# A change to a kernel

A Trainium2 kernel in raw Bass. Each change is traced through the code before it is run; then its result is given, and at the end why.

## The inputs

From the reference program:

~~~python
D_MODEL = 1024
BATCH = 1
SEQ = 512
DEPTH = 1
NSA_HEADS = 8
NSA_GROUPS = 2
HEADS_PER_GROUP = NSA_HEADS // NSA_GROUPS
HEAD_DIM = 64
NSA_WIDTH = NSA_HEADS * HEAD_DIM
KV_WIDTH = NSA_GROUPS * HEAD_DIM
CMP_BLOCK = 32
CMP_STRIDE = 16
CMP_HIDDEN = 256
SEL_BLOCK = 64
SEL_TOPK = 16
WINDOW = 512
Q_BLOCK = 64
ROPE_THETA = 10000.0
FORCED_SCORE = 1.0e4
NEG = -1.0e30
S5_WIDTH = D_MODEL // 2
S5_GROUP = 16
S5_GROUPS = S5_WIDTH // S5_GROUP
S5_STATE = 64
DT_MIN = 1.0e-3
DT_MAX = 1.0e-1
N_BRANCHES = 2
RMS_EPS = 1.0e-6
D_IN = NSA_WIDTH + 6 * KV_WIDTH + 3 * NSA_HEADS + NSA_WIDTH + 2 * S5_WIDTH + N_BRANCHES * D_MODEL
kernel_name = "hybrid_nsa_s5_gated_block"
~~~

The reference program's inputs, by name, type and shape:

~~~text
x: float32 [1, 512, 1024]
norm_g: float32 [1, 1024]
w_in: float32 [1, 1024, 4888]
cmp_pos_k: float32 [1, 32, 64]
cmp_pos_v: float32 [1, 32, 64]
cmp_w1_k: float32 [1, 2048, 256]
cmp_w2_k: float32 [1, 256, 64]
cmp_w1_v: float32 [1, 2048, 256]
cmp_w2_v: float32 [1, 256, 64]
s5_lam_re: float32 [1, 32, 64]
s5_lam_im: float32 [1, 32, 64]
s5_log_dt: float32 [1, 32]
s5_b_re: float32 [1, 32, 64, 16]
s5_b_im: float32 [1, 32, 64, 16]
s5_c_re: float32 [1, 32, 16, 64]
s5_c_im: float32 [1, 32, 16, 64]
s5_d: float32 [1, 512]
w_glu: float32 [1, 512, 512]
b_glu: float32 [1, 512]
w_proj_nsa: float32 [1, 512, 1024]
w_proj_s5: float32 [1, 512, 1024]
w_out: float32 [1, 1024, 1024]
final_g: float32 [1024]
~~~

## The kernel

This version passes the check below. Parts that the changes do not touch are left out, as marked.

~~~python
from contextlib import ExitStack
import concourse.bass as bass
from concourse import mybir
F32 = mybir.dt.float32
F32R = mybir.dt.float32r
ALU = mybir.AluOpType
ACT = mybir.ActivationFunctionType
AX_X = mybir.AxisListType.X
P = 128
T, D = 512, 1024
NT = T // P
KT = D // P
HEADS, GROUPS, DH = 8, 2, 64
HPG = HEADS // GROUPS
NC = 32
S5W = 512
SG, SC, SN = 32, 16, 64
CH = 4
NCH = T // CH
RUN, NRUN = 8, NCH // 8
RUN2 = 4
GP = SG // 2
EPS = 1.0e-6
BIG = 1.0e30
TWO_PI = 6.283185307179586
MAGIC = 12582912.0
PI_A, PI_B = 6.28125, 0.0019340515136718750
PI_C = TWO_PI - PI_A - PI_B
COL = dict(q=0, kc=512, vc=640, ksl=768, vsl=896, kwi=1024, vwi=1152, gl=1280, gn=1304, u=1816, gs=2328,
           mga=2840, mgb=3864)
VAL_N = 2 * P + 3 * HEADS
NRAW, NSPLIT = 3, 2
BLK = 1024
def weight_blocks():
    b = [(f"u{t}", 1) for t in range(4)] + [(f"q{t}", 1) for t in range(4)]
    b += [(n, 1) for n in ("ksl", "kwi", "kc", "vc", "val0", "val1", "val2")]
    b += [(f"w1k{i}", 0) for i in range(4)] + [(f"w1v{i}", 0) for i in range(4)]
    b += [(n, 1) for n in ("gs0", "gs1", "gs2", "gs3", "gn0", "gn1", "glu0", "gn2", "glu1", "gn3")]
    for dp in range(4):
        b += [(f"pb{dp}", 1), (f"mgb{2 * dp}", 1), (f"mgb{2 * dp + 1}", 1)]
        b += [(f"pa{dp}", 1), (f"mga{2 * dp}", 1), (f"mga{2 * dp + 1}", 1)]
    b += [(f"wo{q}_{h}", 1) for q in range(4) for h in range(2)]
    return b
F_LOW_AFTER = ["gn2", "glu1", "gn3", "pb0"]
O_LOW_AFTER = ["gn2", "gn3", "mgb0", "mgb1"]
def two_tiles(step, steps):
    k = steps.index(step)
    return 2 * k, 2 * k + 1
TILE_ORDER = (3, 1, 2, 0)
def attention_steps():
    return [(r, b, i) for r in range(HPG) for b in range(2) for i in TILE_ORDER]
VAL_KT = [(0, 3), (3, 6), (6, 8)]
FILL = dict(gn0=(0, 5), gn1=(6, 10), glu0=(12, 13), glu1=(14, 15), gn2=(16, 20), glu2=(21, 22), glu3=(23, 24), gn3=(26, 31))
def fill_pieces():
    at = {}
    for job, (s0, s1) in FILL.items():
        n = 4 if job[:3] == "glu" else KT
        cuts = [n * k // (s1 - s0 + 1) for k in range(s1 - s0 + 2)]
        for k in range(s1 - s0 + 1):
            at[s0 + k] = (job, cuts[k], cuts[k + 1])
    return at
D_TERM_AT, GELU_AT, Z_SPLIT_AT = (4, 5), (6, 8), (7, 9)
LAG = 3
def bank_plan():
    uses, reads, jobs = [0] * 8, [0] * 8, {}
    def use(job, bank, nreads=1, nfills=1):
        before = reads[bank]
        uses[bank] += nfills
        reads[bank] += nreads
        jobs[job] = (bank, before, uses[bank], reads[bank])
    ring = [0]
    def pj(job, nreads=1, banks=tuple(range(8))):
        use(job, banks[ring[0] % len(banks)], nreads)
        ring[0] += 1
    for kt in range(KT):
# ... lines 76 to 98 left out
    for n in ("HK", "HV", "HT"):
        pj(n)
    pj("KCMP", GROUPS)
    pj("VCMP", 4)
    for t in range(4):
        pj(f"gs{t}")
    for m in range(2):
        pj(f"SCC{m}", 2)
    for m in range(8):
        pj(f"Y{m}")
    for g in range(GROUPS):
        pj(f"PET{g}")
    NS = len(attention_steps())
    for s in range(NS + LAG):
        w = s - LAG
        if s < NS:
            for g in range(GROUPS):
                use(f"S{g}_{s}", 2 * (s % 2) + g)
        if w >= 0:
            for g in range(GROUPS):
                use(f"PT{g}_{w}", 4 + g)
            if w % 8 == 0:
                use(f"O{w // 8}", 6, nfills=0)
        for job in FILL:
            if s == FILL[job][1]:
                use(job, 7)
    ring[0] = 1
    for dp in range(4):
        for kind in ("B", "MB", "A", "MA"):
            for d in (2 * dp, 2 * dp + 1):
                pj(f"{kind}{d}")
    for q in range(4):
        for m in range(2):
            pj(f"W{q}_{m}")
    return jobs
def build_program(nc, a, out):
    blocks = weight_blocks()
    block_at = {n: k for k, (n, _) in enumerate(blocks)}
    split_at, k_split = {}, 0
    for n, split in blocks:
        if split:
            split_at[n] = k_split
            k_split += 1
    split_names = [n for n, s in blocks if s]
    steps = attention_steps()
    NS = len(steps)
    pieces = fill_pieces()
    J = bank_plan()
    ctx = ExitStack()
    with ctx:
        def sb(name, shape, dt=F32):
            return ctx.enter_context(nc.sbuf_tensor(name, shape, dt))
        def shared(name, size, *sets):
            made = {}
            for tensors in sets:
                with ExitStack() as once:
                    for n, shape, dt in tensors:
                        made[n] = once.enter_context(nc.sbuf_tensor(n, shape, dt))
            sb(name, [P, size])
            return made
# ... lines 159 to 163 left out
        m = shared("room_x", 4096,
                   [("x_sb", [P, NT, D], F32)],
                   [("u_perm", [P, 4, CH, NCH], F32), ("probT", [P, 4, T], F32)],
                   [("r_sb", [P, NT, D], F32)])
        x_sb, u_perm, probT, r_sb = (m[n] for n in ("x_sb", "u_perm", "probT", "r_sb"))
        qr = sb("qr", [P, HPG, T])
        m = shared("room_q", 2048, [("qn", [P, HPG, T], F32)], [("tmp", [P, 4, T], F32)])
        qn, tmp = m["qn"], m["tmp"]
        sg_nsa = tmp[:, 2:4, :]
        m = shared("room_k", 1024, [("bb", [P, 2, GP, SC], F32)], [("kr", [P, 2, T], F32)], [("gfin", [P, D], F32)])
        bb, kr, gfin = m["bb"], m["kr"], m["gfin"]
        m = shared("room_v", 1024, [("c_nat", [P, 2, 4, SN], F32)],
                   [("v_tok", [P, NT, 2, P], F32)])
        c_nat, v_tok = m["c_nat"], m["v_tok"]
# ... lines 178 to 192 left out
        b_rows, E, WT, prob, m_hi = m["b_rows"], (m["E_re"], m["E_nim"]), m["WT"], m["prob"], m["m_hi"]
# ... lines 194 to 211 left out
        KR, shift, hidn = m["KR"], m["shift"], m["hidn"]
        m = shared("room_6", 512, [("CS", [P, SG, SC], F32)], [("v_blk", [P, GROUPS, HPG * DH], F32)])
        CS, v_blk = m["CS"], m["v_blk"]
        causal = sb("causal", [P, T])
        ident = sb("ident", [P, P])
        CT = sb("CT", [P, 2, GP, SC])
        s5p = sb("s5p", [P, 15, GP])
# ... lines 219 to 221 left out
        pw = sb("pw", [P, 2, CH, GP])
        pq = sb("pq", [P, 2, RUN, GP])
        ps = sb("ps", [P, 2, RUN2, GP])
        pwt = sb("pwt", [P, 2, CH, GP])
        hid = sb("hid", [P, 2, 2, GROUPS * NC])
        w2 = sb("w2", [P, 2, 2, DH])
        kcT = sb("kcT", [P, GROUPS, NC])
        cmask = sb("cmask", [P, 2, NT, NC])
        gate = sb("gate", [P, NT, HEADS, 3])
        nmax_c = sb("nmax_c", [P, NT, HEADS])
        den_c = sb("den_c", [P, NT, HEADS])
        coef_c = sb("coef_c", [P, NT, HEADS])
        nmax = sb("nmax", [P, NS, GROUPS])
        den = sb("den", [P, NS, GROUPS])
        coef = sb("coef", [P, NS, GROUPS])
        g_in = sb("g_in", [P, KT])
        half_bias = sb("half_bias", [P, 4])
        rms = sb("rms", [P, 6, NT])
        ssq4 = sb("ssq4", [P, NT, 4])
        bank = [ctx.enter_context(nc.psum_tensor(f"bank{i}", [P, 512], F32)) for i in range(8)]
        def sem(name):
            return ctx.enter_context(nc.semaphore(name))
        filled = [sem(f"bank{i}_filled") for i in range(8)]
        drained = [sem(f"bank{i}_drained") for i in range(8)]
        x_in = [sem(f"x{i}_in") for i in range(NT)]
        ident_in, consts_in, rows_in, dt_row_in, dt_spread, b_in, c_in, cmp_in, x_again, gfin_in, g_in_loaded = (sem(n) for n in (
            "ident_in", "consts_in", "rows_in", "dt_row_in", "dt_spread", "b_in", "c_in", "cmp_in", "x_again", "gfin_in", "g_in_loaded"))
# ... lines 249 to 258 left out
        qr_done, kr_done, gate_done, flat_zero, vz_done = (sem(n) for n in (
            "q_roped", "k_roped", "gates_done", "flat_zeroed", "v_blk_zeroed"))
        cs_done, ce_done, cm_done, e_done, p_done, pv_done = (sem(n) for n in (
            "cmp_shifted", "cmp_exp", "cmp_masked", "exp_done", "prob_done", "pv_done"))
        bias_done, th_done, f_split, oT_split, m_split, r_done, fin_sq, fin_var, fin_sqrt, rg_done, root_done, stored = (sem(n) for n in (
            "half_bias_done", "tanh_done", "f_split", "oT_split", "merged_split", "residual_done", "final_squares", "final_variance",
# ... lines 265 to 270 left out
        u_scr = nc.dram_tensor("u_scratch", (S5W, CH, NCH), F32, kind="Internal").ap()
        y_scr = nc.dram_tensor("y_scratch", (S5W, CH, NCH), F32, kind="Internal").ap()
        def bk(job):
            return bank[J[job][0]]
        def open_bank(eng, job):
            b, before, _, _ = J[job]
            if before:
                eng.wait_ge(drained[b], before)
        def fill(ins, job):
            ins.then_inc(filled[J[job][0]], 1)
        def wait_fill(eng, job):
            b, _, fills, _ = J[job]
            eng.wait_ge(filled[b], fills)
        def drain(ins, job):
            ins.then_inc(drained[J[job][0]], 1)
        def wait_drained(eng, job):
            b, _, _, reads = J[job]
            eng.wait_ge(drained[b], reads)
# ... lines 289 to 305 left out
        def wait_used(eng, name):
            if last_job(name) is None:
                eng.wait_ge(part_used, part_at[name])
            else:
                wait_fill(eng, last_job(name))
        raw_count, count = {}, [0] * NRAW
        for k, (n, _) in enumerate(blocks):
            count[k % NRAW] += 32 if n[:3] == "val" or n[:2] in ("gn", "pa") else 16
            raw_count[n] = count[k % NRAW]
        def slot(name):
            return split_at[name] % NSPLIT
# ... lines 317 to 338 left out
        def view(buf, s, dims):
            return buf[:, s, 0:dims[0] * dims[1]].rearrange("p (k n) -> p k n", n=dims[1])
        def wdims(name):
            return block_source(name)[1]
# ... lines 343 to 345 left out
        def _(sp):
            for i in range(NT):
                sp.dma_start(x_sb[:, i, :], a["x"][0, P * i:P * i + P, :]).then_inc(x_in[i], 16)
            def u_to_scratch():
                for t in range(4):
                    wait_drained(sp, f"u{t}")
                    sp.dma_start(u_scr[P * t:P * t + P], u_perm[:, t]).then_inc(u_out, 16)
            def u_from_scratch():
                sp.wait_ge(u_out, 64)
                for m in range(4):
                    wait_drained(sp, f"WT{m}")
                wait_drained(sp, "KR")
                by_pos = u_scr.rearrange("(q r c) s k -> r s c q k", r=2, c=SC)
                for par in range(2):
                    for e in range(CH):
                        row = SN * par + SC * e
                        sp.dma_start(U_sh[row:row + SC], by_pos[par, CH - 1 - e]).then_inc(u_in, 16)
            def y_through_scratch():
                for m in range(8):
                    wait_drained(sp, f"Y{m}")
                by_pos = y_scr.rearrange("(q r c) s k -> r s c q k", r=2, c=SC)
                for par in range(2):
                    for j in range(CH):
                        row = SN * par + SC * j
                        sp.dma_start(by_pos[par, j], Y_sb[row:row + SC]).then_inc(y_out, 16)
                sp.wait_ge(y_out, 16 * 2 * CH)
                sp.dma_start(yT[:, :, :], y_scr.rearrange("(t p) s k -> p t (s k)", p=P)).then_inc(y_in, 16)
            def load(dst, src, s):
                sp.dma_start(dst, src).then_inc(s, 16)
            def small_loads():
                for r, n in enumerate(("s5_c_re", "s5_c_im")):
                    load(c_nat[:, r], a[n][0].rearrange("g c p -> (g c) p").rearrange("(t q) p -> q t p", q=P), c_in)
                load(shift[:, :, :], a["shift"], consts_in)
                load(rope[:, :, :], a["rope"], consts_in)
                load(causal[:, :], a["causal"], consts_in)
                load(cmask[:, :, :, :], a["cmask"], consts_in)
                for r, n in enumerate("kv"):
                    load(w2[:, r], a["cmp_w2_" + n][0].rearrange("(h p) d -> p h d", p=P), cmp_in)
            for k, (name, split) in enumerate(blocks):
# ... lines 385 to 397 left out
                elif name[:2] == "gn":
                    c = COL["gn"] + DH * int(name[2])
                    w = a["w_in"][0].rearrange("(kt p) n -> p kt n", p=P)
                    for g in range(GROUPS):
                        sp.dma_start(dst[:, :, DH * g:DH * g + DH],
                                     w[:, :, c + HPG * DH * g:c + HPG * DH * g + DH]).then_inc(full, 16)
                elif name[:2] == "pa":
                    c = 256 * int(name[2])
                    for g in range(GROUPS):
                        w = a["w_proj_nsa"][0, HPG * DH * g:HPG * DH * g + HPG * DH, c:c + 256]
                        sp.dma_start(dst[DH * g:DH * g + DH], w.rearrange("(r d) n -> d r n", d=DH)).then_inc(full, 16)
                else:
                    sp.dma_start(dst, src).then_inc(full, 16)
# ... lines 411 to 425 left out
        def _(pl):
# ... lines 427 to 431 left out
            nc.gpsimd.memset(flat_v[:, :, :, NC - 1:NC], 0.0).then_inc(flat_zero, 1)
            def low_part(lo, whole, hi, tiles, ready, signal):
                for t in tiles:
                    pl.wait_ge(ready, t + 1)
                    nc.gpsimd.tensor_tensor(lo[:, t, :], whole[:, t, :], hi[:, t, :].bitcast(F32),
                                            ALU.subtract).then_inc(signal, 1)
# ... lines 438 to 456 left out
        def _(ac):
            ac.dma_start(ident[:, :], a["ident"]).then_inc(ident_in, 16)
            ac.dma_start(dt_in[0:GP, :], a["s5_log_dt"][0].rearrange("(q r) -> q r", r=2)).then_inc(dt_row_in, 16)
            for r, n in enumerate(("s5_lam_re", "s5_lam_im")):
# ... lines 461 to 468 left out
            def split_hi(j):
                name = split_names[j]
                dims, k = wdims(name), block_at[name]
                ac.wait_ge(raw_full[k % NRAW], raw_count[name])
                if j >= NSPLIT:
                    wait_used(ac, split_names[j - NSPLIT])
                nc.scalar.activation(view(w_hi, j % NSPLIT, dims), view(raw, k % NRAW, dims), ACT.Copy)\
                    .then_inc(hi_done, 1)
            def after(name):
                if split_at[name] + NSPLIT < len(split_names):
                    split_hi(split_at[name] + NSPLIT)
            def evacuate(job, dst, src, func=ACT.Copy, **kw):
                wait_fill(ac, job)
                drain(nc.scalar.activation(dst, src, func, **kw), job)
            ac.wait_ge(ident_in, 16)
            nc.scalar.activation(rms[:, 5, 0:2], ident[:, 0:2], ACT.Sqrt)
            for i in range(NT + 1):
                if i < NT:
                    ac.wait_ge(x_in[i], 16)
                    junk = (qr, qn)[i // 2][:, 2 * (i % 2):2 * (i % 2) + 2, :].rearrange("p a b -> p (a b)")
                    nc.scalar.activation(junk, x_sb[:, i, :], ACT.Square, accum_out=rms[:, 0, i:i + 1]).then_inc(ssq_done, 1)
                if i > 0:
                    ac.wait_ge(var_done, i)
# ... lines 492 to 499 left out
            wait_drained(ac, "PAR")
            nc.scalar.activation(s5p[:, 0, :], pcol[:, 2 * GP:3 * GP], ACT.Exp).then_inc(s5_dt, 1)
            ac.wait_ge(s5_arg, 1)
            nc.scalar.activation(s5p[:, 3, :], s5p[:, 1, :], ACT.Exp).then_inc(s5_act, 1)
            nc.scalar.activation(s5p[:, 4, :], s5p[:, 2, :], ACT.Sin).then_inc(s5_act, 1)
            nc.scalar.activation(s5p[:, 5, :], s5p[:, 2, :], ACT.Sin, scale=0.5).then_inc(s5_act, 1)
            for t in range(4):
                evacuate(f"u{t}", u_perm[:, t].rearrange("p s (j m) -> p s j m", m=NRUN),
# ... lines 508 to 539 left out
            for g in range(GROUPS):
                rows = slice(DH * g, DH * g + DH)
                evacuate("KCMP", kcT[rows, g, :], bk("KCMP")[rows, 0:NC])
            ac.wait_ge(kr_done, 2)
            for t in range(4):
                evacuate(f"gs{t}", sg_s5[:, t, :], bk(f"gs{t}")[:, :], ACT.Silu)
                after(f"gs{t}")
            for m in range(2):
                ac.wait_ge(cs_done, m + 1)
                e = e_cmp[:, 2 * m:2 * m + 2]
                nc.scalar.activation(e, e, ACT.Exp, scale=-1.0).then_inc(ce_done, 1)
            for m in range(8):
                evacuate(f"Y{m}", Y_sb[:, 2 * m:2 * m + 2, :].rearrange("p a b -> p (a b)"), bk(f"Y{m}")[:, 0:2 * NCH])
# ... lines 553 to 555 left out
            def tanh_free(user):
                if tanh_user[0]:
                    wait_drained(ac, tanh_user[0])
                tanh_user[0] = user
            def fill_part(job):
                kind, t = job[:-1], int(job[-1])
                wait_fill(ac, job)
                tanh_free(job)
                bias = half_bias[:, t:t + 1] if kind == "glu" else 0.0
                nc.scalar.activation(tmp[:, 0, :], bk(job)[:, :], ACT.Tanh, scale=0.5, bias=bias).then_inc(th_done, 1)
                if kind != "glu":
                    after(job)
                elif t % 2:
                    after(f"glu{t // 2}")
            def copy_probs(w):
                n = P * (steps[w][2] + 1)
                if w >= 2:
                    ac.wait_ge(pv_done, 2 * (w - 1))
                evacuate(f"PT1_{w}", probT[:, 2 * (w % 2) + 1, 0:n], bk(f"PT1_{w}")[:, 0:n])
            ac.wait_ge(bias_done, 1)
            for s in range(NS + LAG):
                w = s - LAG
                if w >= 0:
                    copy_probs(w)
                if s < NS:
                    n = P * (steps[s][2] + 1)
                    for g in range(GROUPS):
                        wait_drained(ac, f"S{g}_{s}")
                        pi = prob[:, s % 4, g, 0:n]
                        nc.scalar.activation(pi, pi, ACT.Exp, scale=-1.0, bias=nmax[:, s, g:g + 1],
                                             accum_out=den[:, s, g:g + 1]).then_inc(e_done, 1)
                if s in GELU_AT:
                    for t in two_tiles(s, GELU_AT):
                        ac.wait_ge(yd_done, t + 1)
                        nc.scalar.activation(z[:, t, :].rearrange("p (m j s) -> p s j m", s=CH, j=RUN),
                                             yT[:, t, :].rearrange("p (s j m) -> p s j m", j=RUN, m=NRUN),
                                             ACT.Gelu_apprx_tanh).then_inc(z_done, 1)
                if s in pieces and s == FILL[pieces[s][0]][1]:
                    fill_part(pieces[s][0])
            for dp in range(4):
                for kind, user in (("MB", "B"), ("MA", "A")):
                    for d in (2 * dp, 2 * dp + 1):
                        if d % 2 == 0:
                            after(f"p{user.lower()}{dp}")
                        wait_fill(ac, f"{kind}{d}")
                        tanh_free(f"{user}{d}")
                        drain(nc.scalar.activation(tmp[:, 0, :], bk(f"{kind}{d}")[:, :], ACT.Tanh, scale=0.5), f"{kind}{d}")
                        after(f"mg{user.lower()}{d}")
            nc.scalar.activation(rms[:, 5, 2:4], ident[:, 0:2], ACT.Sqrt)
            for q in range(4):
                after(f"wo{q}_0")
                after(f"wo{q}_1")
                for m in range(2):
                    for i in (2 * m, 2 * m + 1):
                        ac.wait_ge(r_done, 2 * q + m + 1)
                        junk = (qr, z)[q // 2][:, 2 * (q % 2) + m, 256 * (i % 2):256 * (i % 2) + 256]
                        nc.scalar.activation(junk, r_sb[:, i, 256 * q:256 * q + 256], ACT.Square,
                                             accum_out=ssq4[:, i, q:q + 1]).then_inc(fin_sq, 1)
                    if q == 3:
                        ac.wait_ge(fin_var, m + 1)
                        two = slice(2 * m, 2 * m + 2)
                        nc.scalar.activation(rms[:, 2, two], rms[:, 1, two], ACT.Sqrt).then_inc(fin_sqrt, 1)
            for m in range(2):
                i = 2 * m + 1
                ac.wait_ge(rg_done, 4 + m)
                ac.wait_ge(root_done, m + 1)
                nc.scalar.activation(r_sb[:, i, :], r_sb[:, i, :], ACT.Copy, scale=rms[:, 3, i:i + 1]).then_inc(y_ready[i], 1)
        @block.tensor
        def _(pe):
            def mm3(dst, w, x, first, last):
                nc.tensor.matmul(dst, w[0], x[1], start=first, stop=False, skip_group_check=True)
                nc.tensor.matmul(dst, w[1], x[0], start=False, stop=False, skip_group_check=True)
                return nc.tensor.matmul(dst, w[0], x[0], start=False, stop=last, skip_group_check=True)
            def weights(name):
                pe.wait_ge(lo_done, split_at[name] + 1)
                dims = wdims(name)
                return [view(w, slot(name), dims) for w in (w_hi, w_lo)]
            def hT(kt, cols=slice(0, T)):
                return hT_hi[:, kt, cols], hT_lo[:, kt, cols]
            def channel_major(job, name, wait_hT=False, kts=(0, KT)):
                w = weights(name)
                if kts[0] == 0:
                    open_bank(pe, job)
                for kt in range(*kts):
                    if wait_hT:
                        wait_drained(pe, f"xT{kt}")
                    ins = mm3(bk(job)[:, :], [v[:, kt, :] for v in w], hT(kt), kt == 0, kt == KT - 1)
                if kts[1] == KT:
                    fill(ins, job)
            def half_block(job, name, x, cols, kts=(0, 4)):
                w = weights(name)
                if kts[0] == 0:
                    open_bank(pe, job)
                for kt in range(*kts):
                    ins = mm3(bk(job)[:, :], [v[:, kt, cols:cols + P] for v in w], [v[:, kt, :] for v in x], kt == 0, kt == 3)
                if kts[1] == 4:
                    fill(ins, job)
            def four_transposes(job, sources):
                open_bank(pe, job)
                for n, src in enumerate(sources):
                    ins = nc.tensor.transpose(bk(job)[:, P * n:P * n + P], src, ident[:, :])
                fill(ins, job)
# ... lines 658 to 670 left out
            fill(ins, "PAR")
            channel_major("u0", "u0", wait_hT=True)
            pe.wait_ge(b_in, 16 * 2)
            open_bank(pe, "B")
# ... lines 675 to 782 left out
            for m in range(2):
                open_bank(pe, f"SCC{m}")
                for ii in range(2):
                    i = 2 * m + ii
                    for r in range(HPG):
                        c = (ii * HPG + r) * GROUPS * NC
                        ins = nc.tensor.matmul(bk(f"SCC{m}")[:, c:c + GROUPS * NC], qn[:, r, P * i:P * i + P],
                                               kcT[:, :, :].rearrange("p g c -> p (g c)"), start=True, stop=True,
                                               skip_group_check=True)
                fill(ins, f"SCC{m}")
            wait_drained(pe, "TT0")
            wait_drained(pe, "TT1")
            pe.wait_ge(scan_done, 1)
            pe.wait_ge(e_built, 1)
            for m in range(8):
                open_bank(pe, f"Y{m}")
                for k in range(2):
                    gp = 2 * m + k
                    halves = [(slice(SN * par, SN * par + SN), bk(f"Y{m}")[SN * par:SN * par + SN, NCH * k:NCH * k + NCH])
                              for par in range(2)]
                    for rows, dst in halves:
                        nc.tensor.matmul(dst, TT[rows, gp].rearrange("p j c -> p (j c)"), U_sh[rows, gp, :],
                                         start=True, stop=False, skip_group_check=True)
                    for ri in range(2):
                        for rows, dst in halves:
                            ins = nc.tensor.matmul(dst, E[ri][rows, gp].rearrange("p j c -> p (j c)"),
                                                   X[rows, ri, gp, 0:RUN, :].rearrange("p j m -> p (j m)"), start=False, stop=(ri == 1),
                                                   skip_group_check=True)
                fill(ins, f"Y{m}")
            pe.wait_ge(cm_done, 1)
            for g in range(GROUPS):
                four_transposes(f"PET{g}", [e_cmp[:, i, HPG * g:HPG * g + HPG, :].rearrange("p h c -> p (h c)")
                                            for i in range(NT)])
            wait_drained(pe, "VCMP")
            def scores(s):
                r, b, i = steps[s]
                for g in range(GROUPS):
                    open_bank(pe, f"S{g}_{s}")
                for g in range(GROUPS):
                    rows = slice(DH * g, DH * g + DH)
                    ins = nc.tensor.matmul(bk(f"S{g}_{s}")[:, 0:P * (i + 1)], qr[rows, r, P * i:P * i + P],
                                           kr[rows, b, 0:P * (i + 1)], start=True, stop=True, skip_group_check=True)
                    fill(ins, f"S{g}_{s}")
            def transposes(w):
                i = steps[w][2]
                for g in range(GROUPS):
                    job = f"PT{g}_{w}"
                    pe.wait_ge(p_done, 2 * w + g + 1)
                    open_bank(pe, job)
                    for kt in range(i + 1):
                        ins = nc.tensor.transpose(bk(job)[:, P * kt:P * kt + P], prob[:, w % 4, g, P * kt:P * kt + P], ident[:, :])
                    fill(ins, job)
            def weighted_values(w):
                r, b, i = steps[w]
                o = bk(f"O{r}")
                if w % 8 == 0:
                    open_bank(pe, f"O{r}")
                    for g in range(GROUPS):
                        wait_drained(pe, f"PET{g}")
                        nc.tensor.matmul(o[DH * g:DH * g + DH, :], v_blk[:, g, DH * r:DH * r + DH],
                                         peT[:, g].rearrange("p i q -> p (i q)"), start=True, stop=False, skip_group_check=True)
                for g in range(GROUPS):
                    wait_drained(pe, f"PT{g}_{w}")
                for kt in range(i + 1):
                    for g in range(GROUPS):
                        ins = nc.tensor.matmul(o[DH * g:DH * g + DH, P * i:P * i + P], v_tok[:, kt, b, DH * g:DH * g + DH],
                                               probT[:, 2 * (w % 2) + g, P * kt:P * kt + P], start=False, stop=(kt == i),
                                               skip_group_check=True)
                        if kt == i:
                            ins.then_inc(pv_done, 1)
            pe.wait_ge(qr_done, 8)
            pe.wait_ge(kr_done, 2)
            for i in range(NT):
                wait_drained(pe, f"V{i}")
            for s in range(NS + LAG):
                w = s - LAG
                if w >= 0:
                    transposes(w)
                if s < NS:
                    scores(s)
                if s in pieces:
                    job, k0, k1 = pieces[s]
                    kind, t = job[:-1], int(job[-1])
                    if kind == "glu":
                        pe.wait_ge(z_split, 4)
                        half_block(job, f"glu{t // 2}", (z_hi, z_lo), P * (t % 2), (k0, k1))
                    else:
                        channel_major(job, job, kts=(k0, k1))
                if w >= 0:
                    weighted_values(w)
            for dp in range(4):
                pe.wait_ge(f_split, 4)
                for d in (2 * dp, 2 * dp + 1):
                    half_block(f"B{d}", f"pb{dp}", (f_hi, f_lo), P * (d % 2))
                for d in (2 * dp, 2 * dp + 1):
                    channel_major(f"MB{d}", f"mgb{d}")
                pe.wait_ge(oT_split, 4)
                for d in (2 * dp, 2 * dp + 1):
                    half_block(f"A{d}", f"pa{dp}", (oT_hi, oT_lo), P * (d % 2))
                for d in (2 * dp, 2 * dp + 1):
                    channel_major(f"MA{d}", f"mga{d}")
            for q in range(4):
                for h in range(2):
                    w = weights(f"wo{q}_{h}")
                    for m in range(2):
# ... lines 888 to 890 left out
                        for ii in range(2):
                            i = 2 * m + ii
                            for kk in range(4):
                                kt = 4 * h + kk
                                pe.wait_ge(m_split, kt + 1) if q == 0 and m == 0 and ii == 0 else None
                                x = [v[:, kt, P * i:P * i + P] for v in (m_hi, m_lo)]
                                ins = mm3(bk(job)[:, 256 * ii:256 * ii + 256], x, [v[:, kk, :] for v in w],
                                          kt == 0 and ii == 0, kt == KT - 1)
                        if h == 1:
                            fill(ins, job)
                    if h == 0:
                        ins.then_inc(part_used, 1)
        @block.vector
        def _(ve):
            V = nc.vector
            chain = [0]
            def link(ins):
                chain[0] += 1
                ins.then_inc(dve, 1)
                ve.wait_ge(dve, chain[0])
            def tt(o, x, y, op):
                link(V.tensor_tensor(o, x, y, op))
            def ts(o, x, s1, s2, op0, op1=None):
                link(V.tensor_scalar(o, x, s1, s2, op0, op1) if op1 is not None else V.tensor_scalar(o, x, s1, None, op0))
            def stt(o, x, s, y, op0, op1):
                link(V.scalar_tensor_tensor(out=o, in0=x, scalar=s, in1=y, op0=op0, op1=op1))
            MUL, ADD, SUB = ALU.mult, ALU.add, ALU.subtract
            def variance(signal, i0, i1):
                V.tensor_scalar(rms[:, 1, i0:i1], rms[:, 0, i0:i1], 1.0 / D, EPS, MUL, ADD).then_inc(signal, 1)
            def inverse_root(signal_sqrt, count, i0, i1, signal):
                var, root, inv, t = (rms[:, n, i0:i1] for n in (1, 2, 3, 4))
                ve.wait_ge(signal_sqrt, count)
                link(V.reciprocal(inv, root))
                tt(t, inv, inv, MUL)
                tt(t, t, var, MUL)
                ts(t, t, -0.5, 1.5, MUL, ADD)
                V.tensor_tensor(inv, inv, t, MUL).then_inc(signal, 1)
                ve.wait_ge(signal, count)
# ... lines 929 to 951 left out
            stt(ARG, N, -PI_C, ARG, MUL, ADD)
            V.tensor_scalar(ARG, ARG, 3.1415925, -3.1415925, ALU.min, ALU.max).then_inc(s5_arg, 1)
            for r in range(2):
                wait_fill(ve, f"CT{r}")
# ... lines 956 to 979 left out
            def per_channel(v):
                return v.unsqueeze(2).broadcast_to((P, GP, SC))
# ... lines 982 to 1005 left out
            def products(n, re, im, cross):
                shape = (P, GP, n, SC)
                pr, pi = (pw[:, r, 0:n].rearrange("p k q -> p q k").unsqueeze(3).broadcast_to(shape) for r in range(2))
                xr, xi = (v.unsqueeze(2).broadcast_to(shape) for v in (re, im))
                pa, pb = pr_a[:, :, 0:n, :], pr_b[:, :, 0:n, :]
                link(V.tensor_tensor(pa, pr, xi if cross else xr, MUL))
                link(V.tensor_tensor(pb, pi, xr if cross else xi, MUL))
                return pa, pb
# ... lines 1014 to 1029 left out
            for t in range(4):
# ... lines 1031 to 1042 left out
                for half in range(2):
                    r = 2 * (t % 2) + half
                    V.tensor_tensor(qr[dst, r, :], qr[dst, r, :], swapped[dst, r, :], ADD).then_inc(qr_done, 1)
            ve.wait_ge(qr_done, 8)
            for b, job in enumerate(("ksl", "kwi")):
# ... lines 1048 to 1053 left out
                wait_drained(ve, job)
                V.tensor_tensor(kr[:, b, :], kr[:, b, :], swapped[:, b, :], ADD).then_inc(kr_done, 1)
            powers(pq, pw[:, 0, CH - 1], pw[:, 1, CH - 1], RUN)
            powers(ps, pq[:, 0, RUN - 1], pq[:, 1, RUN - 1], RUN2)
# ... lines 1058 to 1070 left out
            for m in range(8):
                wait_drained(ve, f"S{m}")
            def per_group(v, width):
                return v.unsqueeze(1).unsqueeze(3).broadcast_to((P, 2, GP, width))
            def step(dst, src, power, width):
                n = 2 * GP * width
                ta, tb = (t[:, 0:n].rearrange("p (r b c) -> p r b c", r=2, b=GP) for t in (sx_a, sx_b))
                tt(ta, src, per_group(power[0], width), MUL)
                tt(tb, src, per_group(power[1], width), MUL)
                tt(dst, dst, ta, ADD)
                tt(dst[:, 0], dst[:, 0], tb[:, 1], SUB)
                tt(dst[:, 1], dst[:, 1], tb[:, 0], ADD)
# ... lines 1083 to 1116 left out
            for i in range(NT):
                wait_drained(ve, f"V{i}")
            V.tensor_scalar(gate[:, :, :, :], gate[:, :, :, :], 1.0, None, ADD).then_inc(gate_done, 1)
            ve.wait_ge(vz_done, 1)
            wait_fill(ve, "VCMP")
# ... lines 1122 to 1139 left out
            for m in range(2):
                tiles = slice(2 * m, 2 * m + 2)
                e = e_cmp[:, tiles]
                ve.wait_ge(ce_done, m + 1)
                tt(e, e, cmask[:, 0, tiles].unsqueeze(2).broadcast_to((P, 2, HEADS, NC)), MUL)
                link(V.tensor_reduce(den_c[:, tiles], e, AX_X, ALU.add))
            ve.wait_ge(gate_done, 1)
            ts(den_c[:, :, :], den_c[:, :, :], 1.0e-30, None, ALU.max)
            link(V.reciprocal(coef_c[:, :, :], den_c[:, :, :]))
            tt(coef_c[:, :, :], coef_c[:, :, :], gate[:, :, :, 0], MUL)
            V.tensor_tensor(e_cmp[:, :, :, :], e_cmp[:, :, :, :],
                            coef_c[:, :, :].unsqueeze(3).broadcast_to((P, NT, HEADS, NC)), MUL).then_inc(cm_done, 1)
            def fill_part(n, job):
                kind, t = job[:-1], int(job[-1])
                ve.wait_ge(th_done, n + 1)
                if job == "glu0":
                    ve.wait_ge(z_split, 4)
                if kind == "glu":
                    drain(V.scalar_tensor_tensor(out=z[:, t, :], in0=tmp[:, 0, :], scalar=1.0, in1=z[:, t, :],
                                                 op0=ADD, op1=MUL), job)
                    wait_drained(ve, job)
                    wait_drained(ve, f"gs{t}")
                    stt(z[:, t, :], z[:, t, :], 2.0, sg_s5[:, t, :], MUL, MUL)
                    V.tensor_copy(f_hi[:, t, :], z[:, t, :]).then_inc(fhi_done, 1)
                else:
                    drain(V.scalar_tensor_tensor(out=sg_nsa[:, t % 2, :], in0=tmp[:, 0, :], scalar=1.0, in1=bk(job)[:, :],
                                                 op0=ADD, op1=MUL), job)
            def gate_pair(c):
                job = f"O{c}"
                ve.wait_ge(pv_done, 16 * (c + 1))
                wait_drained(ve, f"gn{c}")
                if c > 0:
                    ve.wait_ge(oT_split, c)
                drain(V.tensor_tensor(tmp[:, 1, :], bk(job)[:, :], sg_nsa[:, c % 2, :], MUL), job)
                wait_drained(ve, job)
                V.tensor_copy(oT_hi[:, c, :], tmp[:, 1, :]).then_inc(ohi_done, 1)
            for m in range(8):
                wait_fill(ve, f"Y{m}")
            ve.wait_ge(kr_done, 2)
            fills = 0
            def masked(s, g):
                n, job = P * (steps[s][2] + 1), f"S{g}_{s}"
                wait_fill(ve, job)
                drain(V.tensor_tensor_reduce(prob[:, s % 4, g, 0:n], bk(job)[:, 0:n], causal[:, T - n:T], 1.0,
                                             3.0e38, ADD, ALU.min, nmax[:, s, g:g + 1]), job)
            def copy_probs(w):
                n = P * (steps[w][2] + 1)
                wait_fill(ve, f"PT0_{w}")
                if w >= 2:
                    ve.wait_ge(pv_done, 2 * (w - 1))
                drain(V.tensor_copy(probT[:, 2 * (w % 2), 0:n], bk(f"PT0_{w}")[:, 0:n]), f"PT0_{w}")
            def normalise(s):
                r, b, i = steps[s]
                ve.wait_ge(e_done, 2 * s + 2)
                link(V.reciprocal(coef[:, s, :], den[:, s, :]))
                for g in range(GROUPS):
                    pi = prob[:, s % 4, g, 0:P * (i + 1)]
                    V.tensor_scalar(pi, pi, coef[:, s, g:g + 1], gate[:, i, HPG * g + r, 1 + b:2 + b], MUL, MUL)\
                     .then_inc(p_done, 1)
            for s in range(NS + LAG):
                w = s - LAG
                if w >= 0:
                    copy_probs(w)
                if s >= 11 and s % 8 == 3:
                    gate_pair(s // 8 - 1)
                if s - 1 in pieces and s - 1 == FILL[pieces[s - 1][0]][1]:
                    fill_part(fills, pieces[s - 1][0])
                    fills += 1
                if s < NS:
                    if s >= 4:
                        wait_fill(ve, f"PT1_{s - 4}")
                    for g in range(GROUPS):
                        masked(s, g)
                if 1 <= s <= NS:
                    normalise(s - 1)
                if s in D_TERM_AT:
                    ve.wait_ge(y_in, 16)
                    for t in two_tiles(s, D_TERM_AT):
                        V.scalar_tensor_tensor(out=yT[:, t, :], in0=u_perm[:, t].rearrange("p s k -> p (s k)"),
                                               scalar=d_col[:, t:t + 1], in1=yT[:, t, :], op0=MUL, op1=ADD)\
                         .then_inc(yd_done, 1)
                if s in Z_SPLIT_AT:
                    for t in two_tiles(s, Z_SPLIT_AT):
                        ve.wait_ge(z_done, t + 1)
                        V.tensor_copy(z_hi[:, t, :], z[:, t, :]).then_inc(zhi_done, 1)
            gate_pair(HEADS // 2 - 1)
            ve.wait_ge(oT_split, HEADS // 2)
            for dp in range(4):
                for d in (2 * dp, 2 * dp + 1):
                    wait_drained(ve, f"MB{d}")
                    wait_fill(ve, f"B{d}")
                    drain(V.scalar_tensor_tensor(out=tmp[:, 1 + d % 2, :], in0=tmp[:, 0, :], scalar=1.0,
                                                 in1=bk(f"B{d}")[:, :], op0=ADD, op1=MUL), f"B{d}")
                for d in (2 * dp, 2 * dp + 1):
# ... lines 1234 to 1245 left out
            def residual(q, m):
                job = f"W{q}_{m}"
                wait_fill(ve, job)
                r2 = r_sb[:, 2 * m:2 * m + 2, 256 * q:256 * q + 256]
                V.scalar_tensor_tensor(out=r2, in0=bk(job)[:, :].rearrange("p (i c) -> p i c", i=2), scalar=0.125,
                                       in1=r2, op0=MUL, op1=ADD).then_inc(r_done, 1)
            def times_gain(q, tiles):
                r = r_sb[:, tiles, 256 * q:256 * q + 256]
                n = tiles.stop - tiles.start
                V.tensor_tensor(r, r, gfin[:, 256 * q:256 * q + 256].unsqueeze(1).broadcast_to((P, n, 256)), MUL)\
                 .then_inc(rg_done, 1)
# ... lines 1257 to 1274 left out
def shape_constants():
# ... lines 1276 to 1281 left out
    cos2, sin2 = np.tile(cos, (4, 1)), np.tile(np.concatenate([sin, -sin]), (2, 1))
    rope = np.stack([cos2 * f(-0.125), sin2 * f(-0.125), cos2, sin2], axis=1)
    causal = np.zeros((P, T), f)
# ... lines 1285 to 1294 left out
_INS = ["x", "norm_g", "w_in", "cmp_pos_k", "cmp_pos_v", "cmp_w1_k", "cmp_w2_k", "cmp_w1_v", "cmp_w2_v", "s5_lam_re",
        "s5_lam_im", "s5_log_dt", "s5_b_re", "s5_b_im", "s5_c_re", "s5_c_im", "s5_d", "w_glu", "b_glu", "w_proj_nsa",
        "w_proj_s5", "w_out", "final_g"]
def kernel(**inputs):
# ... lines 1299 to 1304 left out
    for name, v in given.items():
        v = np.ascontiguousarray(v)
        arrays[f"in_{name}"] = v
        args[name] = nc.dram_tensor(f"in_{name}", v.shape, mybir.dt.from_np(v.dtype), kind="ExternalInput").ap()
    out = nc.dram_tensor("out_0", (1, T, D), F32, kind="ExternalOutput").ap()
# ... lines 1310 to 1313 left out
~~~

## The check

Each version is built for the chip and then run in the instruction-level simulator with its race detector on. The run must end, and the outputs must be finite and agree with the reference within bounds. A version can fail by a data race, a semaphore race, a deadlock, NaN or inf, wrong values, a read of memory that it has not written, or a refusal by the build. The simulator fills memory that was never written with NaN and refuses most reads of bytes that still belong to an earlier tile.

## Change 1, to the kernel above

~~~diff
--- before.py
+++ after.py
@@ -46,11 +46,15 @@
 def two_tiles(step, steps):
     k = steps.index(step)
     return 2 * k, 2 * k + 1
-TILE_ORDER = (3, 1, 2, 0)
+TILE_SETS = ((3,), (0, 1), (2,))
 def attention_steps():
-    return [(r, b, i) for r in range(HPG) for b in range(2) for i in TILE_ORDER]
+    return [(r, b, tiles) for r in range(HPG) for b in range(2) for tiles in TILE_SETS]
+def width(tiles):
+    return sum(P * (i + 1) for i in tiles)
+def tile_offsets(tiles):
+    return [(i, width(tiles[:k])) for k, i in enumerate(tiles)]
 VAL_KT = [(0, 3), (3, 6), (6, 8)]
-FILL = dict(gn0=(0, 5), gn1=(6, 10), glu0=(12, 13), glu1=(14, 15), gn2=(16, 20), glu2=(21, 22), glu3=(23, 24), gn3=(26, 31))
+FILL = dict(gn0=(0, 3), gn1=(5, 8), glu0=(10, 11), glu1=(12, 13), gn2=(15, 18), glu2=(19, 20), glu3=(21, 22), gn3=(24, 26))
 def fill_pieces():
     at = {}
     for job, (s0, s1) in FILL.items():
@@ -59,7 +63,7 @@
         for k in range(s1 - s0 + 1):
             at[s0 + k] = (job, cuts[k], cuts[k + 1])
     return at
-D_TERM_AT, GELU_AT, Z_SPLIT_AT = (4, 5), (6, 8), (7, 9)
+D_TERM_AT, GELU_AT, Z_SPLIT_AT = (4, 5), (5, 6), (6, 7)
 LAG = 3
 def bank_plan():
     uses, reads, jobs = [0] * 8, [0] * 8, {}
@@ -108,17 +112,18 @@
         pj(f"Y{m}")
     for g in range(GROUPS):
         pj(f"PET{g}")
-    NS = len(attention_steps())
-    for s in range(NS + LAG):
+    steps = attention_steps()
+    NS = len(steps)
+    for s in range(NS + LAG + 1):
         w = s - LAG
         if s < NS:
             for g in range(GROUPS):
-                use(f"S{g}_{s}", 2 * (s % 2) + g)
-        if w >= 0:
+                use(f"S{g}_{s}", 2 * (s % 2) + g, len(steps[s][2]))
+        if 0 <= w < NS:
             for g in range(GROUPS):
                 use(f"PT{g}_{w}", 4 + g)
-            if w % 8 == 0:
-                use(f"O{w // 8}", 6, nfills=0)
+        if w >= 1 and (w - 1) % 6 == 0:
+            use(f"O{(w - 1) // 6}", 6, nfills=0)
         for job in FILL:
             if s == FILL[job][1]:
                 use(job, 7)
@@ -143,6 +148,7 @@
     steps = attention_steps()
     NS = len(steps)
     pieces = fill_pieces()
+    rows_before = [2 * sum(len(t) for _, _, t in steps[:s]) for s in range(NS + 1)]
     J = bank_plan()
     ctx = ExitStack()
     with ctx:
@@ -231,9 +237,9 @@
         nmax_c = sb("nmax_c", [P, NT, HEADS])
         den_c = sb("den_c", [P, NT, HEADS])
         coef_c = sb("coef_c", [P, NT, HEADS])
-        nmax = sb("nmax", [P, NS, GROUPS])
-        den = sb("den", [P, NS, GROUPS])
-        coef = sb("coef", [P, NS, GROUPS])
+        nmax = sb("nmax", [P, 4, GROUPS, 2])
+        den = sb("den", [P, 4, GROUPS, 2])
+        coef = sb("coef", [P, 4, GROUPS, 2])
         g_in = sb("g_in", [P, KT])
         half_bias = sb("half_bias", [P, 4])
         rms = sb("rms", [P, 6, NT])
@@ -568,22 +574,22 @@
                 elif t % 2:
                     after(f"glu{t // 2}")
             def copy_probs(w):
-                n = P * (steps[w][2] + 1)
+                n = width(steps[w][2])
                 if w >= 2:
                     ac.wait_ge(pv_done, 2 * (w - 1))
                 evacuate(f"PT1_{w}", probT[:, 2 * (w % 2) + 1, 0:n], bk(f"PT1_{w}")[:, 0:n])
             ac.wait_ge(bias_done, 1)
-            for s in range(NS + LAG):
+            for s in range(NS + LAG + 1):
                 w = s - LAG
-                if w >= 0:
+                if 0 <= w < NS:
                     copy_probs(w)
                 if s < NS:
-                    n = P * (steps[s][2] + 1)
                     for g in range(GROUPS):
                         wait_drained(ac, f"S{g}_{s}")
-                        pi = prob[:, s % 4, g, 0:n]
-                        nc.scalar.activation(pi, pi, ACT.Exp, scale=-1.0, bias=nmax[:, s, g:g + 1],
-                                             accum_out=den[:, s, g:g + 1]).then_inc(e_done, 1)
+                        for k, (i, c) in enumerate(tile_offsets(steps[s][2])):
+                            pi = prob[:, s % 4, g, c:c + P * (i + 1)]
+                            nc.scalar.activation(pi, pi, ACT.Exp, scale=-1.0, bias=nmax[:, s % 4, g, k:k + 1],
+                                                 accum_out=den[:, s % 4, g, k:k + 1]).then_inc(e_done, 1)
                 if s in GELU_AT:
                     for t in two_tiles(s, GELU_AT):
                         ac.wait_ge(yd_done, t + 1)
@@ -815,27 +821,36 @@
                                             for i in range(NT)])
             wait_drained(pe, "VCMP")
             def scores(s):
-                r, b, i = steps[s]
+                r, b, tiles = steps[s]
                 for g in range(GROUPS):
                     open_bank(pe, f"S{g}_{s}")
-                for g in range(GROUPS):
-                    rows = slice(DH * g, DH * g + DH)
-                    ins = nc.tensor.matmul(bk(f"S{g}_{s}")[:, 0:P * (i + 1)], qr[rows, r, P * i:P * i + P],
-                                           kr[rows, b, 0:P * (i + 1)], start=True, stop=True, skip_group_check=True)
-                    fill(ins, f"S{g}_{s}")
+                for i, c in tile_offsets(tiles):
+                    n = P * (i + 1)
+                    for g in range(GROUPS):
+                        rows = slice(DH * g, DH * g + DH)
+                        ins = nc.tensor.matmul(bk(f"S{g}_{s}")[:, c:c + n], qr[rows, r, P * i:P * i + P],
+                                               kr[rows, b, 0:n], start=True, stop=True, skip_group_check=True)
+                        if i == tiles[-1]:
+                            fill(ins, f"S{g}_{s}")
+            def blocks_of(tiles):
+                return [(kt, [(i, c) for i, c in tile_offsets(tiles) if i >= kt]) for kt in range(tiles[-1] + 1)]
             def transposes(w):
-                i = steps[w][2]
+                tiles = steps[w][2]
                 for g in range(GROUPS):
                     job = f"PT{g}_{w}"
-                    pe.wait_ge(p_done, 2 * w + g + 1)
+                    pe.wait_ge(p_done, rows_before[w] + len(tiles) * (g + 1))
                     open_bank(pe, job)
-                    for kt in range(i + 1):
-                        ins = nc.tensor.transpose(bk(job)[:, P * kt:P * kt + P], prob[:, w % 4, g, P * kt:P * kt + P], ident[:, :])
+                    col = 0
+                    for kt, at in blocks_of(tiles):
+                        for i, c in at:
+                            ins = nc.tensor.transpose(bk(job)[:, col:col + P], prob[:, w % 4, g, c + P * kt:c + P * kt + P],
+                                                      ident[:, :])
+                            col += P
                     fill(ins, job)
             def weighted_values(w):
-                r, b, i = steps[w]
+                r, b, tiles = steps[w]
                 o = bk(f"O{r}")
-                if w % 8 == 0:
+                if w % 6 == 0:
                     open_bank(pe, f"O{r}")
                     for g in range(GROUPS):
                         wait_drained(pe, f"PET{g}")
@@ -843,23 +858,26 @@
                                          peT[:, g].rearrange("p i q -> p (i q)"), start=True, stop=False, skip_group_check=True)
                 for g in range(GROUPS):
                     wait_drained(pe, f"PT{g}_{w}")
-                for kt in range(i + 1):
+                col = 0
+                for kt, at in blocks_of(tiles):
+                    n = P * len(at)
                     for g in range(GROUPS):
-                        ins = nc.tensor.matmul(o[DH * g:DH * g + DH, P * i:P * i + P], v_tok[:, kt, b, DH * g:DH * g + DH],
-                                               probT[:, 2 * (w % 2) + g, P * kt:P * kt + P], start=False, stop=(kt == i),
-                                               skip_group_check=True)
-                        if kt == i:
+                        ins = nc.tensor.matmul(o[DH * g:DH * g + DH, P * at[0][0]:P * at[0][0] + n],
+                                               v_tok[:, kt, b, DH * g:DH * g + DH], probT[:, 2 * (w % 2) + g, col:col + n],
+                                               start=False, stop=(kt == tiles[-1]), skip_group_check=True)
+                        if kt == tiles[-1]:
                             ins.then_inc(pv_done, 1)
+                    col += n
             pe.wait_ge(qr_done, 8)
             pe.wait_ge(kr_done, 2)
             for i in range(NT):
                 wait_drained(pe, f"V{i}")
-            for s in range(NS + LAG):
+            for s in range(NS + LAG + 1):
                 w = s - LAG
-                if w >= 0:
-                    transposes(w)
                 if s < NS:
                     scores(s)
+                if 0 <= w < NS:
+                    transposes(w)
                 if s in pieces:
                     job, k0, k1 = pieces[s]
                     kind, t = job[:-1], int(job[-1])
@@ -868,8 +886,8 @@
                         half_block(job, f"glu{t // 2}", (z_hi, z_lo), P * (t % 2), (k0, k1))
                     else:
                         channel_major(job, job, kts=(k0, k1))
-                if w >= 0:
-                    weighted_values(w)
+                if w >= 1:
+                    weighted_values(w - 1)
             for dp in range(4):
                 pe.wait_ge(f_split, 4)
                 for d in (2 * dp, 2 * dp + 1):
@@ -1166,7 +1184,7 @@
                                                  op0=ADD, op1=MUL), job)
             def gate_pair(c):
                 job = f"O{c}"
-                ve.wait_ge(pv_done, 16 * (c + 1))
+                ve.wait_ge(pv_done, 12 * (c + 1))
                 wait_drained(ve, f"gn{c}")
                 if c > 0:
                     ve.wait_ge(oT_split, c)
@@ -1178,30 +1196,34 @@
             ve.wait_ge(kr_done, 2)
             fills = 0
             def masked(s, g):
-                n, job = P * (steps[s][2] + 1), f"S{g}_{s}"
+                job = f"S{g}_{s}"
                 wait_fill(ve, job)
-                drain(V.tensor_tensor_reduce(prob[:, s % 4, g, 0:n], bk(job)[:, 0:n], causal[:, T - n:T], 1.0,
-                                             3.0e38, ADD, ALU.min, nmax[:, s, g:g + 1]), job)
+                for k, (i, c) in enumerate(tile_offsets(steps[s][2])):
+                    n = P * (i + 1)
+                    drain(V.tensor_tensor_reduce(prob[:, s % 4, g, c:c + n], bk(job)[:, c:c + n], causal[:, T - n:T], 1.0,
+                                                 3.0e38, ADD, ALU.min, nmax[:, s % 4, g, k:k + 1]), job)
             def copy_probs(w):
-                n = P * (steps[w][2] + 1)
+                n = width(steps[w][2])
                 wait_fill(ve, f"PT0_{w}")
                 if w >= 2:
                     ve.wait_ge(pv_done, 2 * (w - 1))
                 drain(V.tensor_copy(probT[:, 2 * (w % 2), 0:n], bk(f"PT0_{w}")[:, 0:n]), f"PT0_{w}")
             def normalise(s):
-                r, b, i = steps[s]
-                ve.wait_ge(e_done, 2 * s + 2)
-                link(V.reciprocal(coef[:, s, :], den[:, s, :]))
+                r, b, tiles = steps[s]
+                ve.wait_ge(e_done, rows_before[s + 1])
+                n = len(tiles)
+                link(V.reciprocal(coef[:, s % 4, :, 0:n], den[:, s % 4, :, 0:n]))
                 for g in range(GROUPS):
-                    pi = prob[:, s % 4, g, 0:P * (i + 1)]
-                    V.tensor_scalar(pi, pi, coef[:, s, g:g + 1], gate[:, i, HPG * g + r, 1 + b:2 + b], MUL, MUL)\
-                     .then_inc(p_done, 1)
-            for s in range(NS + LAG):
+                    for k, (i, c) in enumerate(tile_offsets(tiles)):
+                        pi = prob[:, s % 4, g, c:c + P * (i + 1)]
+                        V.tensor_scalar(pi, pi, coef[:, s % 4, g, k:k + 1], gate[:, i, HPG * g + r, 1 + b:2 + b], MUL, MUL)\
+                         .then_inc(p_done, 1)
+            for s in range(NS + LAG + 1):
                 w = s - LAG
-                if w >= 0:
+                if 0 <= w < NS:
                     copy_probs(w)
-                if s >= 11 and s % 8 == 3:
-                    gate_pair(s // 8 - 1)
+                if s >= 10 and s % 6 == 4:
+                    gate_pair((s - 10) // 6)
                 if s - 1 in pieces and s - 1 == FILL[pieces[s - 1][0]][1]:
                     fill_part(fills, pieces[s - 1][0])
                     fills += 1
~~~

### Trace

1. Hunks in order.
 - `TILE_SETS`, `attention_steps`, `width`, `tile_offsets`: 32 steps become 24, with widths 512, 384, 384.
 - `FILL`, `GELU_AT`, `Z_SPLIT_AT`: new step numbers.
 - `bank_plan`: S jobs get `len(tiles)` reads, the O jobs move to `w - 1`, one more trip.
 - `rows_before`: new list for `e_done` and `p_done`.
 - `nmax`, `den`, `coef`: now `[P, 4, GROUPS, 2]`, slot `s % 4`.
 - ScalarE: copy width, per-tile Exp, trip guard.
 - TensorE: `scores`, `blocks_of`, `transposes`, `weighted_values`, with scores ahead of transposes and values one trip later.
 - VectorE: `pv_done` threshold 12, per-tile `masked` and `normalise`, `gate_pair` at `s % 6 == 4`.

2. Shapes. `tile_offsets((0, 1))` gives (0, 0), (1, 128). The scores write columns 0:128 and 128:384 of a 512-column bank. Tile 3 writes 0:512, tile 2 writes 0:384. Each fits one 2 KiB bank. The three small tensors shrink from 64 to 16 floats each, so space falls. Slices such as `nmax[:, s % 4, g, k:k + 1]` are [P, 1], the form that bias, `accum_out` and the scalar operands need.

3. Does the second `start=True` in an S bank harm tile 0? The Trainium skill's PSUM page says that it clears the bank's bits, not its data, and no later matmul accumulates on tile 0. The `fill` rides on tile 1's matmul for each `g`; the PSUM page has matmuls start and complete in program order, so tile 0's scores have landed too.

4. Transposed layout for (0, 1). `blocks_of` gives kt 0: [(0,0),(1,128)], kt 1: [(1,128)]. `transposes` puts prob columns 0:128, 128:256, 256:384 (c 128 + P) into bank columns 0, 128, 256. `weighted_values` at kt 0 has n = 256, output columns 0:256, rhs 0:256; at kt 1 output 128:256, rhs 256:384. Queries and keys match. Sets (3,) and (2,) reduce to the old form. Values agree.

5. Tile 0's output columns never see `stop=True`, because stop comes at kt 1. Can that matter? Every one of these matmuls carries `skip_group_check=True`, and the PSUM page says that `last_mm` has no observable effect. O's opening matmuls cover both halves and all 512 columns before the accumulating ones, so the sum is well seeded.

6. Counts on `e_done` and `p_done`. `rows_before` is 0, 2, 6, 8, 10, ..., 64. Exp issues 2·len per step and `normalise(s)` waits for `rows_before[s + 1]`: 2, 6, 8. `p_done` rises in order g, then k; transposes at w = 1 wait for 2+2 = 4 (g 0) and 6 (g 1). At w = 23 the counts are 63 and 64. They match the producers.

7. S bank reads: two drains for set (0, 1), one otherwise. `use(..., len(steps[s][2]))` counts the same, so the wait before Exp covers both reduces. `scores(s)` needs `masked(s-2)`, from VectorE trip s-2.

8. Four-slot statistics. `masked(4)` rewrites `nmax` slot 0; its reader Exp(0) was awaited by `normalise(0)` on trip 1. Exp(4) rewrites `den` slot 0 after S_4 drained, hence after the linked reciprocal of step 0. `coef` slot 0 is rewritten on trip 5; trip 4 waited for PT1_0, whose transposes waited for all `p_done` of step 0. prob slot 0 is protected by the same `wait_fill(ve, f"PT1_{s - 4}")`.

9. Does the new TensorE order close a cycle? On trip s it runs scores(s), transposes(s-3), piece, values(s-4). transposes(s-3) need `normalise(s-3)` on VectorE trip s-2, and PT(s-4) drained on trip s-1. VectorE's and ScalarE's trip s begins with copy_probs(s-3), needing only scores(s) and the transposes, both ahead of that trip's piece and values. Their wait `pv_done >= 2*(w-1)` needs values through w-2, which TensorE issued on trip s-1. For w = 2 that is value 2 after values(0). The probT slot w%2 was last read by values(w-2), so the overwrite is ordered. On trip 27 w = 24: no copy or transpose, values(23) runs, total 48.

10. O bank. Plan uses fall at w-1 = 0, 6, 12, 18, matching `w % 6 == 0` inside `weighted_values`, and r = w//6. `gate_pair(0)` on trip 10 waits for 12, reached by values(5) on TensorE trip 9. TensorE trip 10 opens O1 only after transposes(7), so VectorE's copy_probs(7) can pass and reach the gate. Trips 16 and 22 need 24 and 36, reached on 15 and 21. The last gate follows the loop and needs 48.

11. FILL cuts: gn0 0,2,4,6,8; gn3 0,2,5,8; glu 0,2,4. Every job is completed. Bank 7: glu1 opens on trip 12 and needs glu0 drained on VectorE trip 12, behind copy_probs(9), whose transposes precede the piece. glu2 at 19 and glu3 at 21 have the same shape. gn3 ends at 26 and VectorE takes it on trip 27, inside the range. sg_nsa slot 0 is rewritten by gn2 on trip 19, after gate 0 on 10; slot 1 by gn3 on 27, after gate 1 on 16.

12. z chain. D terms on trips 4 and 5 raise `yd_done` to 2 and 4; the Gelu on ScalarE trips 5 and 6 consumes them; z_hi on VectorE trips 6 and 7 consumes those. glu0 starts at 10 behind `z_split` 4. No cycle appears.

13. GpSimd low parts: their placement is among the left-out lines, but the two name lists indicate it. `gate_pair(1)` on trip 16 waits for oT_split 1, listed at gn2; gn2's high part follows gn1 (trip 8), and f tile 0 is ready on 12. `gate_pair(2)` on 22 waits for tile 1 at gn3; the gn3 split follows gn2 (trip 18) and f tile 2 is ready on 21, one trip ahead. Gate 3 needs tile 2 at mgb0, split after gn3 (trip 26), with f tile 3 from trip 23. These close if the lists mean what they say.

14. r_sb's reload overlaps probT. Its wait is not printed, so whether it depends on the `pv_done` total cannot be settled. Room sharing for prob and m_hi stays covered: VectorE passes `pv_done >= 48`, after all transposes, before the merge.

15. No fault follows from the printed lines. The riskiest new access is reuse of the four-slot `nmax`/`den`/`coef`; it is closed by `ve.wait_ge(e_done, rows_before[s + 1])`, the PT1 fill wait and, for `den`, ScalarE's `wait_drained(ac, f"S{g}_{s}")`. The remaining doubt is an unseen count tied to the old 32 steps. The forecast is a pass.

Verdict before the run: it passes the check (chance of passing: 87 in 100).

### Result

The version passed the check. It also gave the right result on a Trainium2 chip.

## Why change 1 passed

A near version deadlocked:

~~~text
DeadlockException: Deadlock detected!
simulate(): machine quiescent with 18 timeline(s) still parked — deadlock:
  core 0 I-188: parked on SemWait { wait: SyncWait { sync_type: semaphore, id: 135, ant_name: Some("w_lo_done"), wait_mode: sem_ge_imm, wait_value: Some(29), wait_reg: None }, receive_overhead_ns: 0 }
  core 0 I-2875: parked on SemWait { wait: SyncWait { sync_type: semaphore, id: 171, ant_name: Some("oT_split"), wait_mode: sem_ge_imm, wait_value: Some(4), wait_reg: None }, receive_overhead_ns: 12 }
[cut]
~~~

From that version to this one:

~~~diff
--- before.py
+++ after.py
@@ -55,5 +55,5 @@
     return [(i, width(tiles[:k])) for k, i in enumerate(tiles)]
 VAL_KT = [(0, 3), (3, 6), (6, 8)]
-FILL = dict(gn0=(0, 3), gn1=(5, 8), glu0=(10, 11), glu1=(12, 13), gn2=(15, 18), glu2=(19, 20), glu3=(21, 22), gn3=(24, 27))
+FILL = dict(gn0=(0, 3), gn1=(5, 8), glu0=(10, 11), glu1=(12, 13), gn2=(15, 18), glu2=(19, 20), glu3=(21, 22), gn3=(24, 26))
 def fill_pieces():
     at = {}
~~~

The place most easily broken is the last fill job. VectorE handles a job one trip after it ends: `if s - 1 in pieces and s - 1 == FILL[pieces[s - 1][0]][1]`. Its loop is `range(NS + LAG + 1)` with NS = 24 and LAG = 3, so s stops at 27. With `gn3=(24, 26)` the call comes on trip 27, and `gate_pair(3)` after the loop finds gn3 drained.

The near version has `gn3=(24, 27)`. TensorE and ScalarE still do their part on trip 27, but VectorE would need trip 28. Its `drain` of gn3 is never issued, and `wait_drained(ve, f"gn{c}")` in `gate_pair(3)` never passes. The fourth `oT_split` increment then cannot come. The message shows a wait for `oT_split` at 4, likely TensorE's `pe.wait_ge(oT_split, 4)` before the A jobs. It also shows `w_lo_done` at 29. Counted through `weight_blocks`, low part 29 is pa0's, next after mgb1, the last name in `O_LOW_AFTER`. The GpSimd queue likely stopped there for the fourth oT tile; its lines and the parked gn3 wait are not printed.

The rule comes from the code: a consumer one trip behind needs its producer to end by trip 26.

The trace in hindsight. The forecast was right. Step 11 decided it: gn3 ends at 26 and VectorE takes it on trip 27, inside the range. The near version moves exactly that number. Steps 9 and 10 close the other ordering risks, and their counts hold: 48 `pv_done` increments, and gates at trips 10, 16 and 22. Step 13 rested on left-out GpSimd lines, read from the two name lists, and step 14 left the wait of the `r_sb` reload open. The pass settles both doubts for the simulator, and the correct chip result shows no harm there. Step 15 named the four-slot statistics as the riskiest access; the near run shows the end of the `FILL` schedule to be at least as tight.

To carry over. When a change shortens a software-pipelined loop and renumbers the jobs placed in it, check for each engine that the last job's end plus that engine's delay still falls inside the loop range, since a skipped trip also skips its semaphore increment.
